# A change to a kernel

A Trainium2 kernel in raw Bass. Each change is traced through the code before it is run; then its result is given, and at the end why.

## The inputs

From the reference program:

~~~python
D_MODEL = 1024
BATCH = 1
SEQ = 512
DEPTH = 2
N_A = max(1, DEPTH // 2)
N_B = DEPTH - N_A
HGRN_HEADS = 8
HGRN_DK = D_MODEL // HGRN_HEADS
HGRN_DV = D_MODEL // HGRN_HEADS
HGRN_FDIM = HGRN_HEADS * HGRN_DK
HGRN_CHUNK = 16
SB_HEADS = 8
SB_HEAD_DIM = 128
SB_DIM = SB_HEADS * SB_HEAD_DIM
SB_QBLOCK = 128
PEER_HEADS = 4
PEER_NKEYS = 128
PEER_N = PEER_NKEYS * PEER_NKEYS
PEER_DK = 256
PEER_TOPK = 16
PEER_TOKEN_BLOCK = 128
NORM_EPS = 1e-6
DEPTH_2 = 1
CONV_CH = 512
CONV_WIDTH = 31
N_HEADS = 8
N_KV_HEADS = 2
HEAD_DIM = 64
WINDOW = 128
ATTN_BLOCK = 128
N_GROUPS = 4
EXPERTS_PER_GROUP = 8
N_EXPERTS = N_GROUPS * EXPERTS_PER_GROUP
EXPERT_TOP_K = 2
D_FF_EXPERT = 512
MOE_BLOCK = 128
Q_DIM = N_HEADS * HEAD_DIM
KV_DIM = N_KV_HEADS * HEAD_DIM
IN_COLS = 2 * CONV_CH + Q_DIM + 2 * KV_DIM + 2 * D_MODEL
_drawn_inputs = setup_inputs
def setup_inputs(seed=0):
    out = dict(first_inputs(seed))
    for name, value in second_inputs(seed + 1).items():
        if name != "x":
            out[name + "_2"] = value
    return out
def setup_inputs(seed=0):
    import zlib
    import numpy as np
    out = dict(_drawn_inputs(seed))
    spreads = {}
    factors = {'norm_mix_g': 3.157,
     'norm_ffn_g': 3.292,
     'hgrn_onorm_g': 2.845,
     'kv_ada_b': 3.149,
     'kv_norm_g': 3.787,
     'ln_conv_g_2': 2.969,
     'ln_conv_b_2': 3.198,
     'sinks_2': 3.951,
     'b_expert_2': 9.667,
     'b_group_2': 3.629}
    for name, (base, spread) in spreads.items():
        noise = np.random.default_rng([zlib.crc32(name.encode()), seed]).standard_normal(out[name].shape)
        drawn = base * np.exp(spread * noise) if base else spread * noise
        out[name] = __import__('jax').numpy.asarray(drawn.astype(out[name].dtype))
    for name, factor in factors.items():
        out[name] = (out[name] * factor).astype(out[name].dtype)
    return out
~~~

## The kernel

This version passes the check below. Parts that the changes do not touch are left out, as marked.

~~~python
import concourse.bass as bass
from concourse import mybir
from contextlib import ExitStack
F32 = mybir.dt.float32
I32 = mybir.dt.int32
U32 = mybir.dt.uint32
ALU = mybir.AluOpType
ACT = mybir.ActivationFunctionType
AXIS_X = mybir.AxisListType.X
P = 128
D = 1024
SEQ = 512
TT = SEQ // P
KD = D // P
# ... lines 15 to 24 left out
def build_program(nc, A, out):
    ctx = ExitStack()
    with ctx:
# ... lines 28 to 43 left out
        psum = ctx.enter_context(nc.psum_tensor("psum", [P, 8, 512], F32))
# ... lines 45 to 55 left out
        def bank(b, off=0, *dims, parts=(0, P)):
            pat, step = [], 1
            for d in reversed(dims or (512,)):
                if isinstance(d, tuple):
                    pat.append([d[0], d[1]])
                    step = d[0] * d[1]
                else:
                    pat.append([step, d])
                    step *= d
            return bass.AP(psum, parts[0] * 4096 + b * 512 + off, [[4096, parts[1]]] + pat[::-1])
# ... lines 66 to 84 left out
        for hf in range(2):
# ... lines 86 to 94 left out
        for hf in range(2):
# ... lines 96 to 101 left out
        for hf in range(2):
# ... lines 103 to 171 left out
        def matmuls(pe, o, lhs, rhs, n, start=True, stop=True):
            for k in range(n):
                last = pe.matmul(o, lhsT=lhs(k), rhs=rhs(k), start=start and k == 0, stop=stop and k == n - 1)
            return last
# ... lines 176 to 1438 left out
        SLOPE = [2.0 ** (-8.0 * (h + 1) / AH) for h in range(AH)]
        CV = lambda c, o, n: mem("r6", c * PADW + o, n)
        K_2 = lambda t0, n, parts=(0, P): mem("r6", CC * PADW + t0, n, parts=parts)
        V_2 = lambda blk, c0=0, n=P: mem("r6", CC * PADW + 5 * P + blk * P + c0, n)
        C_SMALL = CC * PADW + 10 * P
        CCOL = lambda c, r, n=1: mem("r6", C_SMALL + c * CROWS + r, n)
        st2 = lambda off, h, n=2: mem("r6", C_SMALL + 136 + (h % 2) * 64 + off, n)
        SINKS = lambda h=0, n=1: mem("r6", C_SMALL + 264 + h, n)
        MIX2C = lambda k=0, n=1: mem("r6", C_SMALL + 272 + k, n)
        CONV_ROWS = mem("moda", 3 * D, 512, parts=(0, CROWS))
        SQ2 = lambda c: mem("moda", 3 * D + c * 256, 256)
        FINAL_ROW, FFN_ROW, LAST_ROW = (mem("moda", i * D, D) for i in range(3))
        X6 = lambda hf, k, o=0, n=256: mem("r1", hf * 2 * D + k * 256 + o, n)
        Y2 = lambda hf, c, n=256: mem("r0", hf * 2 * D + c * 256, n)
        QO = lambda hf, j, o=0, n=256, parts=(0, P): mem("r0", hf * 2 * D + D + j * 256 + o, n, parts=parts)
        S2 = lambda hf, h, o=0, *dims: mem("r1", (h % 2) * 512 + o, *(dims or (512,)))
        PT2 = lambda hf, h, o=0, n=512: mem("r1", D + (h % 2) * 512 + o, n)
        GC = lambda m, o=0, n=256: mem("r5", m * 256 + o, n)
        GA = lambda m, o=0, n=256: mem("r5", 2 * D + m * 256 + o, n)
        HEAD = lambda h: (64 * (h // 4), 64)
        NGRP, EPG = 4, 8
        NE = NGRP * EPG
        NL = NGRP + NE
        LOGITS = lambda t: m2(M_LG + t * NL, NL)
        ATT2 = [(j, h) for j in range(AH + 2) for h in (j - 2, j - 1, j)]
        def by_head2(order):
            return [f"{name}{j - lag}" for j in range(AH + 2) for lag, name in order if 0 <= j - lag < AH]
        GATES2 = ["gc0", "gc1", "gc2", "gc3", "ga0", "ga1", "ga2", "ga3"]
        apart = lambda order: GATES2 + by_head2(order)
        beside = lambda order, at: [n for j in range(AH + 2) for n in
                                    [f"{name}{j - lag}" for lag, name in order[:at] if 0 <= j - lag < AH] + GATES2[j:j + 1]
                                    + [f"{name}{j - lag}" for lag, name in order[at:] if 0 <= j - lag < AH]]
        PE_HEADS = ((0, "z"), (1, "tr"), (2, "av"))
        ACT_HEADS = ((1, "pt"), (2, "oe"), (0, "ex"))
        C_PE = [(four("turn") + ["g0", "g1", "a0", "a1", "q0", "q1", "kk", "vv"] + heads
                 + middle + four("mc") + last)
                for heads, middle, last in ((apart(PE_HEADS), four("ma") + ["ln1", "ln2"], four("o") + four("turn7_") + ["lg0", "lg1"]),
                                            (beside(PE_HEADS, 1), ["ln1", "ma0", "ma1", "ln2", "ma2", "ma3"],
                                             ["o0", "o2", "o1", "o3", "turn7_0", "turn7_1", "lg0", "turn7_2", "turn7_3", "lg1"]))]
        C_ACT = [(norms + [f"x6_{k}" for k in range(KD)]
                  + ["g0", "g1", "q0", "q1", "kk", "vv"] + heads + four("ysq") + ["lnrms", "silu"]
                  + last)
                 for norms, heads, last in (
                     (["sq5_0", "rms5_0", "sq5_1", "rms5_1", "sq6_0", "rms6_0", "sq6_1", "rms6_1"], apart(ACT_HEADS),
                      ["sq7_0", "rms7_0", "sq7_1", "rms7_1"] + [f"x7_{k}" for k in range(KD)]),
                     ([f"x5_{k}" for k in range(KD)] + ["sq5_1", "rms5_1", "sq6_1", "rms6_1"],
                      [n for n in beside(ACT_HEADS, 3) if n[:2] != "ga"] + four("ga") + four("sc"),
                      ["sq7_0", "rms7_0", "x7_4", "x7_5", "sq7_1", "rms7_1", "x7_6", "x7_7"]))]
        C_DVE = [(norms + ["cv0", "cv1"]
                  + by_head2(((1, "sec"), (0, "fs"), (0, "fm"))) + middle + four("mc")
                  + last + ["lg0", "lg1"])
                 for norms, middle, last in (
                     (["h5_0", "h5_1", "raw0", "raw1"], four("ma") + ["cen", "nrm"], ["h0", "h1", "xn0", "xn1"]),
                     (["h5_1", "raw1"], ["cen", "ma0", "ma1", "nrm", "ma2", "ma3"], ["h0", "xn0", "h1", "xn1"]))]
        C_PE[1][0:0] = four("turn5_")
        c_pe, c_act, c_dve = by_half(C_PE), by_half(C_ACT), by_half(C_DVE)
        LN_BANKS = ((0, 1), (2, 4))
        C_LAST_USE = ["g1", "a1", "q1", "vv", "gc1", "gc3", "ga1", "ga3", "ma3", "mc3", "o1", "o3"]
        def window_pool(pool):
            link = linker(pool, "pool")
            pool.wait_ge(sem("a_dve"), a_dve(1, "lev31"))
            link(pool.iota(RW, pattern=[[1, 2 * P]], base=-P, channel_multiplier=-1, allow_small_or_imprecise_dtypes=True))
            link(pool.affine_select(out=RW, in_=RW, compare_op=ALU.is_ge, fill=NEG, base=P, pattern=[[-1, 2 * P]],
                                    channel_multiplier=1))
            link(pool.affine_select(out=RW, in_=RW, compare_op=ALU.is_ge, fill=NEG, base=-1, pattern=[[1, 2 * P]],
                                    channel_multiplier=-1))
            pool.sem_inc(sem("window"), 1)
        RW = mem("not_first", 256, 2 * P)
        def second_pe(pe, hf):
            on_act = lambda name: pe.wait_ge(sem("c_act"), c_act(hf, name))
            on_dve = lambda name: pe.wait_ge(sem("c_dve"), c_dve(hf, name))
            did = lambda ins: ins.then_inc(sem("c_pe"), 1)
            def turned_both(src):
                for b in range(4):
                    for k in (2 * b, 2 * b + 1):
                        for i in range(2):
                            last = pe.transpose(bank(b, (k % 2) * 256 + i * P, P), src(2 * hf + i, k), ident)
                    did(last)
            def project(i, b, rhs, m):
                w = wslot(i)
# ... lines 1519 to 1529 stand in the diff
                    last = pe.transpose(bank(k // 2, (k % 2) * 256 + t * P, P), mem("r0", (2 + t) * D + k * P, P), ident)
                    if k % 2:
                        did(last)
            def product(i, b, src):
                if b == 0:
                    w_arrived(pe, i)
                w = wslot(i).rearrange("p k n -> p (k n)").rearrange("p (j n) -> p j n", n=D)
                for m in (2 * b, 2 * b + 1):
                    last = matmuls(pe, bank(b, m % 2 * 256, 256), lambda k: w[:, k, m * P:(m + 1) * P], lambda k: src(hf, k), 4)
                did(last)
            x6 = lambda k: X6(hf, k)
            first = marks[f"in2{hf}"]
            if hf == 0:
                pe.wait_ge(sem("c_const"), 16 * C_LOADS)
                pe.wait_ge(sem("b_act"), b_act(1, "sc3"))
                for c in range(CC):
                    last = pe.transpose(bank(0, c * CROWS, CROWS), CONV_ROWS[:, c * P:(c + 1) * P], mem("ident", 0, CROWS, parts=(0, CROWS)))
                last.then_inc(sem("conv_tr"), 1)
            if hf == 0:
                yield
                yield
                on_dve("raw1")
                pe.wait_ge(sem("conv_cols"), 1)
                turned_both(lambda t, k: mem("r0", t * D + k * P, P))
                yield
                on_act("x6_7")
            else:
                pe.wait_ge(sem("c_dve"), c_dve(0, "lg1"))
# ... lines 1558 to 1573 stand in the diff
                for p in range(2):
                    if hf:
                        did(project_tile(i, b + p, 1, 2 * p))
                    else:
                        project(i, b + p, x6, 2 * p)
                        yield
            i = first + 2
            w_arrived(pe, i)
            for b in range(2):
                on_act(f"g{b}")
                for p in range(2):
                    for k in range(KD):
                        for a in range(2):
                            last = pe.matmul(bank(b, p * 256, 256, parts=(64 * a, 64)),
                                             lhsT=wslot(i)[:, k, a * 256 + (2 * b + p) * 64:a * 256 + (2 * b + p) * 64 + 64],
                                             rhs=x6(k), start=k == 0, stop=k == KD - 1, skip_group_check=True)
                did(last)
                yield
            i = first + 3
            w_arrived(pe, i)
            on_dve("cv0")
            did(matmuls(pe, bank(2, 0, 256), lambda k: wslot(i)[:, k, 0:P], x6, KD))
            on_dve("cv1")
            for t in range(2):
                last = matmuls(pe, bank(3, t * P, P), lambda k: X6(hf, k, t * P, P), lambda k: wslot(i)[:, k, P:2 * P], KD)
            did(last)
            yield
            def gate(j):
                i = first + 4 + j // 2
                if j % 2 == 0:
                    w_arrived(pe, i)
                if hf == 0:
                    on_act((["q0", "q1", "kk", "vv"] + GATES2)[j])
                elif j >= 4:
                    on_act(GATES2[j - 4])
                project(i, 4 * hf + j % 4, x6, j % 2 * 2)
            if hf == 0:
                for j in range(KD):
                    gate(j)
                    yield
                on_act("ga3")
            else:
                on_act("vv")
            for j in range(AH + 2):
                h = j
                if h < AH:
                    if h >= 2:
                        on_dve(f"fs{h - 2}")
                    for i in range(2):
                        last = pe.matmul(bank(h % 2, i * 256, 256), lhsT=QO(hf, h % 4, i * P, P, HEAD(h)),
                                         rhs=K_2((2 * hf + i) * P, 2 * P, HEAD(h)), start=True, stop=True)
                    did(last)
                if hf and j < KD:
                    gate(j)
                h = j - 1
                if 0 <= h < AH:
                    on_dve(f"sec{h}")
                    if h:
                        on_act(f"pt{h - 1}")
                    for n in range(4):
                        last = pe.transpose(bank(2, n * P, P), S2(hf, h, n * P, P), ident)
                    did(last)
                h = j - 2
                if 0 <= h < AH:
                    on_act(f"pt{h}")
                    if h:
                        on_act(f"oe{h - 1}")
                    for blk, o, src, n in ((1, 0, P, 2 * P), (0, 0, 0, P), (2, P, 3 * P, P)):
                        last = pe.matmul(bank(3, (h % 2) * 256 + o, n, parts=HEAD(h)),
                                         lhsT=V_2(2 * hf + blk, HEAD(h)[0], 64), rhs=PT2(hf, h, src, n),
                                         start=blk == 1, stop=blk != 1, skip_group_check=True)
                    did(last)
                yield
            on_act("oe7")
            def conv_sum():
                pe.wait_ge(sem("tap"), CW * CC * (hf + 1))
                did(matmuls(pe, bank(LN_BANKS[hf][0], 0, 256), lambda c: ones, lambda c: Y2(hf, c), CC))
            def conv_squares():
                on_act("ysq3")
                did(matmuls(pe, bank(LN_BANKS[hf][1], 0, 256), lambda c: ones, lambda c: SQ2(c), CC))
# ... lines 1654 to 1714 left out
        def second_act(act, hf):
            on_pe = lambda name: act.wait_ge(sem("c_pe"), c_pe(hf, name))
            on_dve = lambda name: act.wait_ge(sem("c_dve"), c_dve(hf, name))
            on_self = lambda name: act.wait_ge(sem("c_act"), c_act(hf, name))
            did = lambda ins: ins.then_inc(sem("c_act"), 1)
# ... lines 1720 to 1725 left out
            if hf:
                for k in range(KD):
                    if k % 2 == 0:
                        on_pe(f"turn5_{k // 2}")
                    did(act.activation(X6(hf, k, 0, P), bank(k // 2, (k % 2) * 256, P), ACT.Copy, scale=MIX2C(k)))
# ... lines 1731 to 1747 left out
            for k in range(KD):
                if k % 2 == 0:
                    on_pe(f"turn{k // 2}")
                did(act.activation(X6(hf, k, hf * P, 256 - hf * P), bank(k // 2, (k % 2) * 256 + hf * P, 256 - hf * P), ACT.Copy,
# ... lines 1752 to 1840 left out
            on_act = lambda name: dve.wait_ge(sem("c_act"), c_act(hf, name))
# ... lines 1842 to 2332 left out
                    sp.wait_ge(sem("c_act"), c_act(1, "silu"))
                    sp.wait_ge(sem("c_pe"), c_pe(1, "ga3"))
                if (e, m) == (1, 2):
                    sp.wait_ge(sem("c_act"), c_act(1, "silu"))
# ... lines 2337 to 2340 left out
                    sp.wait_ge(sem("c_act"), c_act(1, "x7_7"))
# ... lines 2342 to 2475 left out
        nothing = lambda eng: None
# ... lines 2477 to 2540 left out
~~~

## The check

Each version is built for the chip and then run in the instruction-level simulator with its race detector on. The run must end, and the outputs must be finite and agree with the reference within bounds. A version can fail by a data race, a semaphore race, a deadlock, NaN or inf, wrong values, a read of memory that it has not written, or a refusal by the build. The simulator fills memory that was never written with NaN and refuses most reads of bytes that still belong to an earlier tile.

## Change 1, to the kernel above

~~~diff
--- before.py
+++ after.py
@@ -1519,11 +1519,14 @@
                 for p in range(2):
                     last = matmuls(pe, bank(b, p * 256, 256), lambda k: w[:, k, (m + p) * P:(m + p + 1) * P], rhs, KD)
                 did(last)
-            def project_tile(i, b, t, m):
+            def project_tile(i, b, t, m, copied="x6_7"):
                 w = wslot(i)
                 for p in range(2):
-                    last = matmuls(pe, bank(b, p * 256 + t * P, P), lambda k: w[:, k, (m + p) * P:(m + p + 1) * P],
-                                   lambda k: X6(hf, k, t * P, P), KD)
+                    for k in range(KD):
+                        if p == 0:
+                            on_act(copied if b else f"{copied[:3]}{max(k, 1)}")
+                        last = pe.matmul(bank(b, p * 256 + t * P, P), lhsT=w[:, k, (m + p) * P:(m + p + 1) * P],
+                                         rhs=X6(hf, k, t * P, P), start=k == 0, stop=k == KD - 1)
                 return last
             def turned_tile(t):
                 for k in range(KD):
@@ -1558,16 +1561,14 @@
                 pe.wait_ge(sem("first_normed"), 2)
                 turned_tile(0)
                 yield
-                on_act("x5_7")
                 for n, b in (("g", 0), ("a", 2)):
                     i = first + (n == "a")
                     w_arrived(pe, i)
                     for p in range(2):
-                        project_tile(i, b + p, 0, 2 * p)
+                        project_tile(i, b + p, 0, 2 * p, "x5_7")
                         yield
                 on_dve("raw1")
                 turned_tile(1)
-                on_act("x6_7")
             for n, b in (("g", 0), ("a", 2)):
                 i = first + (n == "a")
                 w_arrived(pe, i)
~~~

### Trace

1. Hunks in order.
 - Hunk 1 rewrites `project_tile`. It gains `copied="x6_7"`. The `matmuls(...)` call becomes an explicit loop over `k`. For `p == 0` each trip first issues `on_act(...)` on semaphore `c_act`. The output is still `bank(b, p*256 + t*P, P)`, reading `w` and `X6(hf, k, t*P, P)` in r1.
 - Hunk 2a drops `on_act("x5_7")` between the first `yield` and the tile-0 projections into banks 0 to 3.
 - Hunk 2b passes `"x5_7"` as `copied` for tile 0.
 - Hunk 2c drops `on_act("x6_7")` after `turned_tile(1)`. Tile-1 calls are `did(project_tile(i, b + p, 1, 2 * p))` and use the default.

2. Names. `copied[:3]` gives `"x5_"` or `"x6_"`, so the waits for b = 0 are `x5_1, x5_1, x5_2, ... x5_7`, or the same with `x6_`. `C_ACT[1]` holds `x5_0..x5_7` in its norms and `x6_0..x6_7` from the common list, so each name exists for half 1. Is `project_tile` ever called for half 0, where no `x5_` name exists? The calls stand in the half-1 branch and under `if hf:`, so no. `on_act` is defined earlier in `second_pe` and closes over the same `hf`.

3. Semaphore values. ACT issues `did(act.activation(X6(hf, k, 0, P), ...))` once per k, so `c_act` rises by one for each x5 copy, in list order. The x6 loop does likewise. The body of `by_half` is left out; the old code used it for `x5_7` and `x6_7`, and the adjacent names in the same flat list are its neighbours. ScalarE is strict FIFO by the Trainium skill's tensor engine page, and the increment is attached to each activation, so count `x5_k` implies copies 0 to k are complete. All the printed increments of `c_act` come from ACT, and the new waits only compare against values it passes, so no additional increment can satisfy one.

4. Data for tile 0, b = 0, p = 0. At k = 0 the wait is `x5_1`, and the matmul reads `X6(1, 0, 0, 128)`, written by `x5_0`: covered. At k = 1 the wait is `x5_1`: exact. At k = 4 the wait is `x5_4`: exact. At k = 7 it is `x5_7`. For p = 1 no wait is issued, but the same PE stream has already passed `x5_7`, so all eight columns are ready. Can PE run the moving read ahead of the wait? Only LDWEIGHTS is pulled ahead, and the stationary operand is `w`, whose arrival is guarded by `w_arrived(pe, i)` before the call. Matmuls stay in order.

5. Banks for tile 0. `turned_tile(0)` puts k in `bank(k // 2, (k % 2)*256)`: k = 0, 1 in bank 0; 2, 3 in bank 1; 4, 5 in bank 2; 6, 7 in bank 3. The first projection overwrites bank 0 columns 0..127 and 256..383. With a plain `x5_0` wait, ACT would still be reading bank 0 for k = 1. Does `max(k, 1)` close this? Yes: the first wait is `x5_1`, after which ACT reads only banks 1 to 3. PE writing bank 0 beside ACT reading bank 1 is a pair on different banks and is clean.

6. Next calls. b + p = 1 enters with `b` nonzero, so `copied` is `"x5_7"` for every k. Bank 1 is first written after all copies are out. The same holds for banks 2 and 3. These repeated waits are already satisfied and cost only time.

7. Tile 1. `on_dve("raw1")` stays ahead of `turned_tile(1)`, which writes columns 128..255 and 384..511 of banks 0 to 3. The ACT loop for hf = 1 reads `bank(k // 2, (k % 2)*256 + 128, 128)` into `X6(1, k, 128, 128)`. The PE then runs `project_tile(first, 0, 1, 0)`: waits `x6_1, x6_1, x6_2, ... x6_7`. Bank 0 has been read for k = 0 and 1 at the first write. The operand `X6(1, k, 128, 128)` is ready at each k by the same count. The remaining calls use b = 1, 2, 3 and wait on `x6_7` throughout.

8. Could `x6_1` be passed too early through an older count? It lies after all x5, sq5_1, rms5_1, sq6_1 and rms6_1 in the list, and the semaphore climbs through them, so reaching it requires the real x6 copies. Tile 1's copies also wait for `turn0` and on, after the transposes.

9. Readers after the removed waits. `did` on a tile-1 projection marks g0, g1, a0, a1. ACT takes g0 only after its x6 copies and only once the last matmul of that call has marked g0, so it never reads bank 0 during the group. The group in `project(...)` for third-slot weights uses `x6` for the full width, and it comes after PE passed `x6_7`. Dropping the early wait therefore leaves no later PE reader uncovered.

10. Accumulation flags. Each group has `start` at k = 0 and `stop` at k = 7, with the p = 0 group closed before p = 1 starts. A start clears bits for all of bank 0 but not data, so the tile-0 results in columns 0..127 and 256..383 survive when tile 1 writes 128..255 and 384..511. Nothing accumulates onto them afterwards. No other PE write lands inside a group, since there is no `yield` inside `project_tile`.

11. Deadlock. Could PE wait on a copy that needs a PE step not yet issued? The x5 copies need `turn5_0..3`, all four issued and marked by `turned_tile(0)` before any new wait. The x6 copies need `turn0..3`, issued by `turned_tile(1)`. `C_PE[1]` lists `turn5_` four, then `turn` four, then g0; tile-0 projections carry no `did`, so counts still match. `w_arrived` now precedes the `x5_7` wait; a weight load needing an x5 copy is not visible (its code is left out), and the copies themselves depend on PE only through already issued transposes, so ACT advances while PE waits there.

12. DVE access to banks 0 to 3 in this window: half-1 `h5_1` and `raw1` bodies are left out. The transposes already wrote these banks before the removed waits, and after `raw1` for tile 1, so an early projection enters no bank that PE was not already writing there.

13. Legality. The matmul takes the same operand shapes, fp32 output of 128 columns inside one bank, and the same start and stop values as the helper gave.

14. Weighing. No fault was found. The riskiest new access is the first write to bank 0 while ACT is still copying; `max(k, 1)` holds it until k = 0 and k = 1 have left bank 0, and `copied if b` holds the other banks to the last copy. The forecast is a pass.

Verdict before the run: it passes the check (chance of passing: 94 in 100).

### Result

The version passed the check. It also gave the right result on a Trainium2 chip.

## Why change 1 passed

A near version failed with a data race:

~~~text
PsumBankConflict: PSUM bank conflict (core 0): PE WRITE(psum) and the earlier Activation READ(psum) both use PSUM bank 0, partitions 0-31, and nothing orders them: the earlier instruction is Activation instruction #497 and engine PE is only synchronized with Activation instructions through #496.
Prior Instruction I-9931 : ACT Activation out=[dt.float32@arena_set+24832:[[53056, 128], [1, 128]]] in=[dt.float32@psum_set+256:[[4096, 128], [1, 128]], 0, dt.float32@arena_set+46729:[[53056, 128], [1, 1]], 0] func=ActivationFunctionType.Copy  update:S[c_act]++1
[cut]
~~~

From that version to this one:

~~~diff
--- before.py
+++ after.py
@@ -1525,5 +1525,5 @@
                     for k in range(KD):
                         if p == 0:
-                            on_act(copied if b else f"{copied[:3]}{k}")
+                            on_act(copied if b else f"{copied[:3]}{max(k, 1)}")
                         last = pe.matmul(bank(b, p * 256 + t * P, P), lhsT=w[:, k, (m + p) * P:(m + p + 1) * P],
                                          rhs=X6(hf, k, t * P, P), start=k == 0, stop=k == KD - 1)
~~~

The weak spot is the first matmul of `project_tile` into bank 0. This change removes `on_act("x5_7")` and `on_act("x6_7")`, so PE starts projecting while ACT is still copying transposes out of the same banks. Copies k = 0 and k = 1 both read bank 0, because the source is `bank(k // 2, (k % 2) * 256, P)`. The operand for k = 0 needs only copy 0, but the bank is free only after copy 1. `max(k, 1)` makes the first wait `x5_1` (or `x6_1`). Banks 1 to 3 are entered with `copied if b`, the last copy.

The near version waited on `{k}`, so on `x5_0`. Its message names ACT's read at `psum_set+256` with 128 columns, which is bank 0, k = 1, tile 0 (a tile-1 copy would start at 384). PE was synchronized through #496 and the read is #497: one copy short. The race report names the bank; the PSUM skill page gives the rule, that two engines on one bank and quadrant collide even at disjoint columns. The `x6_0` wait for tile 1 had the same gap, likely, but the message does not show it. Before the change the full waits on `x5_7` and `x6_7` covered both.

The trace in hindsight. The forecast was right. Step 5 decided it: it saw that a plain `x5_0` wait leaves ACT reading bank 0 for k = 1, which is the near version's reported conflict, and that `max(k, 1)` closes it. Step 7 carried the same reasoning to tile 1. One detail of step 9 is false: the third-slot matmuls (`i = first + 2`) are not a `project(...)` call but an explicit `pe.matmul` loop with `rhs=x6(k)`; they still come after PE passed `x6_7`, so its conclusion holds. Steps 3, 11 and 12 touched left-out lines: `by_half`, the weight loads, and the DVE bodies `h5_1` and `raw1`. The pass settles in the simulator the doubts over counts, deadlock and DVE use of the banks; the correct chip run agrees for the results.

To carry over. When a wait on the last of several copies is split into a wait per operand slice, check each first PSUM write against every copy that still reads that bank, not just against the copy that supplies the operand.
